# A change to a kernel

A Trainium2 kernel in Tile. Each change is traced through the code before it is run; then its result is given, and at the end why.

## The inputs

From the reference program:

~~~python
D_MODEL = 1024
BATCH = 1
SEQ = 2048
DEPTH = 1
GDN_HEADS = 8
GDN_HEAD_DIM = 128
GDN_WIDTH = GDN_HEADS * GDN_HEAD_DIM
GDN_CONV = 4
CHUNK = 64
CONV_WIDTH = 1024
SHORT_CONV = 3
MIX_WIDTH = GDN_WIDTH + CONV_WIDTH
EPS = 1e-6
PROJ_SPLITS = (
    3 * GDN_WIDTH,
    GDN_WIDTH,
    GDN_HEADS,
    GDN_HEADS,
    CONV_WIDTH,
    CONV_WIDTH,
    CONV_WIDTH,
    CONV_WIDTH,
)
PROJ_WIDTH = sum(PROJ_SPLITS)
kernel_name = "hybrid_gdn_shortconv_block"
_drawn_inputs = setup_inputs
def setup_inputs(seed: int = 0) -> dict:
    key = jax.random.key(seed)
    ks = jax.random.split(key, 12)
    f32 = jnp.float32
    x = jax.random.normal(ks[0], (BATCH, SEQ, D_MODEL), f32)
    norm_in_w = 1.0 + 0.02 * jax.random.normal(ks[1], (DEPTH, D_MODEL), f32)
    w_in = jax.random.normal(ks[2], (DEPTH, D_MODEL, PROJ_WIDTH), f32) * D_MODEL ** -0.5
    conv_qkv_w = jax.random.normal(ks[3], (DEPTH, GDN_CONV, 3 * GDN_WIDTH), f32) * GDN_CONV ** -0.5
    A_log = jnp.log(jax.random.uniform(ks[4], (DEPTH, GDN_HEADS), f32, minval=1.0, maxval=16.0))
    dt = jnp.exp(jax.random.uniform(ks[5], (DEPTH, GDN_HEADS), f32,
                                    minval=math.log(1e-3), maxval=math.log(1e-1)))
    dt_bias = dt + jnp.log(-jnp.expm1(-dt))
    gdn_norm_w = 1.0 + 0.02 * jax.random.normal(ks[6], (DEPTH, GDN_HEAD_DIM), f32)
    conv_w = jax.random.normal(ks[7], (DEPTH, SHORT_CONV, CONV_WIDTH), f32) * SHORT_CONV ** -0.5
    conv_b = 0.01 * jax.random.normal(ks[8], (DEPTH, CONV_WIDTH), f32)
    w_out = jax.random.normal(ks[9], (DEPTH, MIX_WIDTH, D_MODEL), f32) * MIX_WIDTH ** -0.5
    final_norm_w = 1.0 + 0.02 * jax.random.normal(ks[10], (D_MODEL,), f32)
    return {"x": x, "norm_in_w": norm_in_w, "w_in": w_in, "conv_qkv_w": conv_qkv_w,
            "A_log": A_log, "dt_bias": dt_bias, "gdn_norm_w": gdn_norm_w,
            "conv_w": conv_w, "conv_b": conv_b, "w_out": w_out,
            "final_norm_w": final_norm_w}
def setup_inputs(seed=0):
    import zlib
    import numpy as np
    out = dict(_drawn_inputs(seed))
    spreads = {}
    factors = {'norm_in_w': 2.811, 'gdn_norm_w': 7.763, 'conv_b': 8.0, 'final_norm_w': 2.923}
    for name, (base, spread) in spreads.items():
        noise = np.random.default_rng([zlib.crc32(name.encode()), seed]).standard_normal(out[name].shape)
        drawn = base * np.exp(spread * noise) if base else spread * noise
        out[name] = jnp.asarray(drawn.astype(out[name].dtype))
    for name, factor in factors.items():
        out[name] = (out[name] * factor).astype(out[name].dtype)
    return out
~~~

## The kernel

This version passes the check below.

~~~python
import math
from contextlib import ExitStack
import concourse.bass as bass
import concourse.tile as tile
from concourse import mybir
from concourse.masks import make_identity
from concourse._compat import with_exitstack
F32 = mybir.dt.float32
F32R = mybir.dt.float32r
F16 = mybir.dt.float16
I32 = mybir.dt.int32
AF = mybir.ActivationFunctionType
ALU = mybir.AluOpType
P = 128
EPS = 1e-6
NT4 = 6
SHIFT = (0, 3, 5)
PACE = 1.75
XL = (3, 3)
PAIR = (1,0)
END = (0,1)
WS = 4
NG = (2, 2)
TG = 2
WBEG = 2
PSUM = bass.MemoryType.PSUM
DRAM = bass.MemoryType.DRAM
@with_exitstack
def hybrid_layer_kernel(ctx, tc, x, norm_in_w, w_in, conv_qkv_w, A_log, dt_bias, gdn_norm_w,
                        conv_w, conv_b, w_out, final_norm_w, out):
    nc = tc.nc
    PE, ACT, DVE, POOL, SP = nc.tensor, nc.scalar, nc.vector, nc.gpsimd, nc.sync
    T, D = x.shape[-2], x.shape[-1]
    H = A_log.shape[-1]
    G = conv_b.shape[-1] // P
    KD = D // P
    HALF = T // 2
    BLK = min(512, HALF)
    NB = HALF // BLK
    NC = HALF // P
    CB = BLK // P
    KM = H + G
    NW = min(512, D)
    NN = D // NW
    R = H * NC
    xf = x[0]
    w_in, w_out = w_in[0], w_out[0]
    outf = out[0]
    w_in_v = w_in.rearrange("(k p) n -> p k n", p=P)
    w_out_v = w_out.rearrange("(k p) n -> p k n", p=P)
    colq, colk, colv, colz = 0, H * P, 2 * H * P, 3 * H * P
    colba = 4 * H * P
    colb = colba + 2 * H
    colc = colb + G * P
    colh = colc + G * P
    colzc = colh + G * P
    const = ctx.enter_context(tc.tile_pool(name="const", bufs=1))
    dram = ctx.enter_context(tc.tile_pool(name="dram", bufs=1, space=DRAM))
    psd = ctx.enter_context(tc.tile_pool(name="psd", bufs=2, space=PSUM))
    pst = ctx.enter_context(tc.tile_pool(name="pst", bufs=2, space=PSUM))
    psr = ctx.enter_context(tc.tile_pool(name="psr", bufs=2, space=PSUM))
    pso = ctx.enter_context(tc.tile_pool(name="pso", bufs=2, space=PSUM))
    def ps_dense():
        return psd.tile([P, 512], F32, tag="d", name="ps_d")
    def ps_t():
        return pst.tile([P, 512], F32, tag="t", name="ps_t")
    def ps_o():
        return pso.tile([P, 512], F32, tag="o", name="ps_o")
    def ps_r():
        return psr.tile([P, 512], F32, tag="r", name="ps_r")
    mixd = dram.tile([T // P, P, KM, P], F32, name="mixd")
    hp = ctx.enter_context(tc.tile_pool(name="hp", bufs=1))
    wst = ctx.enter_context(tc.tile_pool(name="wst", bufs=2))
    sm = ctx.enter_context(tc.tile_pool(name="sm", bufs=2))
    tp = ctx.enter_context(tc.tile_pool(name="tp", bufs=NT4))
    hd = ctx.enter_context(tc.tile_pool(name="hd", bufs=1))
    once = hd.tile([P, NC, P], F32, tag="vp", name="once")
    rows_a, rows_b, mid = once[:, 0, :], once[:, 1, :], once[:, 2, :]
    xt0 = []
    for i in range(0, CB, 2):
        x2 = hd.tile([P, 2, NC * P], F32, tag=("kq", "NA")[i // 2], name="x2", bufs=2)
        xt0 += [x2[:, 0, 0:D], x2[:, 1, 0:D]]
    raw0 = wst.tile([P, KD, P], F32, tag="wr", name="raw")
    nexpA = const.tile([P, H], F32, name="nexpA")
    dtb = const.tile([P, H], F32, name="dtb")
    n1, n2, n3 = 4 * 3 * H, 3 * G, G
    for i in range(CB):
        SP.dma_start(xt0[i], xf[i * P:(i + 1) * P, :])
        if i == 0:
            SP.dma_start(rows_b[0:KD, :], norm_in_w[0].rearrange("(t c) -> t c", c=P))
            SP.dma_start(rows_b[KD:KD + 1, :], gdn_norm_w)
    SP.dma_start(raw0, w_in_v[:, :, colk:colk + P])
    ident = const.tile([P, P], F32, name="ident")
    make_identity(nc, ident)
    ones = const.tile([P, P], F32, name="ones")
    POOL.memset(ones, 1.0)
    incl = const.tile([P, P], F32, name="incl")
    POOL.affine_select(out=incl, in_=ones, pattern=[[1, P]], compare_op=ALU.is_ge, fill=0.0,
                       base=0, channel_multiplier=-1)
    after = const.tile([P, P], F32, name="after")
    POOL.affine_select(out=after, in_=ones, pattern=[[-1, P]], compare_op=ALU.is_ge, fill=0.0,
                       base=-1, channel_multiplier=1)
    POOL.affine_select(out=mid, in_=ones, pattern=[[0, P]], compare_op=ALU.is_ge, fill=0.0,
                       base=P // 2 - 1, channel_multiplier=-1)
    cent = const.tile([P, P], F32, name="cent")
    DVE.tensor_tensor(cent, incl, mid, op=ALU.subtract)
    half_pow = const.tile([P, max(NC, 8)], F32, name="half_pow")
    POOL.memset(half_pow, 0.5)
    nhalf_pow = const.tile([P, max(NC, 8)], F32, name="nhalf_pow")
    POOL.memset(nhalf_pow, -0.5)
    cols_a = const.tile([P, P], F32, name="cols_a")
    cols_b = const.tile([P, KD + 1], F32, name="cols_b")
    pw = ps_t()
    PE.transpose(pw[:, 0:KD + 1], rows_b[0:KD + 1, :], ident[0:KD + 1, 0:KD + 1])
    DVE.tensor_copy(cols_b, pw[:, 0:KD + 1])
    expo = const.tile([P, 1], F32, name="expo")
    POOL.memset(expo, float("inf"))
    def pow2_below(out, sq, gain):
        r = sm.tile([P, 1], F32, tag="p2", name="p2")
        DVE.tensor_scalar(r, sq, 1e-30, None, op0=ALU.max)
        POOL.tensor_tensor(r, r, nhalf_pow[:, 0:1], op=ALU.pow)
        DVE.tensor_tensor(r.bitcast(I32), r.bitcast(I32), expo.bitcast(I32), op=ALU.bitwise_and)
        DVE.tensor_scalar(out, r, gain, None, op0=ALU.mult)
    cols_x = const.tile([P, KD], F32, name="cols_x")
    sx = const.tile([P, 1], F32, name="sx")
    isx = const.tile([P, 1], F32, name="isx")
    def scale_x():
        m = sm.tile([P, KD], F32, tag="m8", name="m8", bufs=1)
        DVE.tensor_tensor(m, cols_b[:, 0:KD], cols_b[:, 0:KD], op=ALU.mult)
        m1 = sm.tile([P, 1], F32, tag="m1", name="m1", bufs=1)
        DVE.tensor_reduce(m1, m, axis=mybir.AxisListType.X, op=ALU.max)
        pt = ps_t()
        PE.transpose(pt[0:1, 0:P], m1, ident)
        m2 = sm.tile([1, 1], F32, tag="m2", name="m2", bufs=1)
        DVE.tensor_reduce(m2, pt[0:1, 0:P], axis=mybir.AxisListType.X, op=ALU.max)
        pt = ps_t()
        PE.matmul(pt[:, 0:1], ones[0:1, :], m2, start=True, stop=True)
        pow2_below(sx, pt[:, 0:1], 256.0)
        DVE.reciprocal(isx, sx)
        DVE.tensor_scalar(cols_x, cols_b[:, 0:KD], sx, None, op0=ALU.mult)
    scale_x()
    def load_rows():
        SP.dma_start(nexpA, A_log.to_broadcast([P, H]))
        SP.dma_start(dtb, dt_bias.to_broadcast([P, H]))
        SP.dma_start(rows_a[0:n1, :], conv_qkv_w[0].rearrange("j (t c) -> (j t) c", c=P))
        SP.dma_start(rows_a[n1:n1 + n2, :], conv_w[0].rearrange("j (t c) -> (j t) c", c=P))
        SP.dma_start(rows_a[n1 + n2:n1 + n2 + n3, :], conv_b[0].rearrange("(t c) -> t c", c=P))
    def use_rows():
        n = n1 + n2 + n3
        pw = ps_t()
        PE.transpose(pw[:, 0:n], rows_a[0:n, :], ident[0:n, 0:n])
        DVE.tensor_copy(cols_a[:, 0:n], pw[:, 0:n])
        ACT.activation(nexpA, nexpA, AF.Exp)
        DVE.tensor_scalar(nexpA, nexpA, -1.0, None, op0=ALU.mult)
    def wq(j, t):
        i = j * 3 * H + t
        return cols_a[:, i:i + 1]
    def wc(j, t):
        i = n1 + j * G + t
        return cols_a[:, i:i + 1]
    def bc(t):
        i = n1 + n2 + t
        return cols_a[:, i:i + 1]
    gnw = cols_b[:, KD:KD + 1]
    fold = const.tile([P, P], F32, name="fold")
    DVE.tensor_tensor(fold[:, 0:32], ident[:, 0:32], ident[:, 32:64], op=ALU.add)
    DVE.tensor_tensor(fold[:, 0:32], fold[:, 0:32], ident[:, 64:96], op=ALU.add)
    DVE.tensor_tensor(fold[:, 0:32], fold[:, 0:32], ident[:, 96:128], op=ALU.add)
    for a in range(1, 4):
        DVE.tensor_copy(fold[:, a * 32:(a + 1) * 32], fold[:, 0:32])
    S_all = const.tile([P, H, P], F32, name="S_all")
    Wt = [const.tile([P, NC, P], F32, name=f"Wt{i}") for i in range(2)]
    for w in Wt:
        POOL.memset(w, 0.0)
    Vt = const.tile([P, NC, 64], F32, name="Vt")
    POOL.memset(Vt, 0.0)
    halo = const.tile([P, 3 * H, 3], F32, name="halo")
    POOL.memset(halo, 0.0)
    halo_c = const.tile([P, G, 2], F32, name="halo_c")
    POOL.memset(halo_c, 0.0)
    tasks = []
    clock = [0]
    done = set()
    def spawn(gen, wait=0):
        tasks.append([clock[0] + wait, gen])
    def slot():
        clock[0] += 1
        for t in list(tasks):
            if t[0] <= clock[0]:
                try:
                    t[0] = clock[0] + next(t[1])
                except StopIteration:
                    tasks.remove(t)
    def need(*keys):
        while not all(k in done for k in keys):
            yield 1
    held = []
    def hold():
        while held:
            yield 1
        held.append(1)
    live = [0]
    def room(n=1):
        while live[0] + n > NT4:
            yield 1
    def free4(n=1):
        live[0] -= n
    def t4(name):
        while live[0] >= NT4:
            slot()
        live[0] += 1
        return tp.tile([P, HALF + 3], F32, tag="t4", name=name)
    def sumsq(acc, src):
        junk = sm.tile([P, P], mybir.dt.bfloat16, tag="junk", name="junk")
        ACT.activation(junk, src, AF.Square, accum_out=acc)
    xs_all = [({}, {}), ({}, {})]
    def load_x(half, b):
        xt = []
        t0 = half * HALF + b * BLK
        if half == 0 and b == 0:
            xts[half, b] = xt0
            return
        if b == 0:
            for i in range(0, CB, 2):
                x2 = hd.tile([P, 2, NC * P], F32, tag=("kq", "NA")[i // 2], name="x2", bufs=2)
                xt += [x2[:, 0, 0:D], x2[:, 1, 0:D]]
            for i in range(CB):
                SP.dma_start(xt[i], xf[t0 + i * P:t0 + (i + 1) * P, :])
        else:
            for i in range(CB):
                yield from room()
                xt.append(t4("xx")[:, 0:D])
                SP.dma_start(xt[i], xf[t0 + i * P:t0 + (i + 1) * P, :])
        xts[half, b] = xt
    def norm_x(half, b):
        for xx in xts[half, b]:
            s2 = sm.tile([P, 2], F32, tag="s2", name="s2", bufs=4)
            nj = (D + 511) // 512
            if half == 0:
                junk = hd.tile([P, NC * P], F32, tag="E", name="junk")
                ACT.activation(junk[:, 0:D], xx, AF.Square, accum_out=s2[:, 0:1])
                nj = 0
            for j in range(nj):
                w = min(512, D - j * 512)
                junk = ps_t()
                ACT.activation(junk[:, 0:w], xx[:, j * 512:j * 512 + w], AF.Square,
                               accum_out=s2[:, j:j + 1])
            if half:
                yield NG[0]
            ss = s2[:, 0:1]
            if nj == 2:
                DVE.tensor_tensor(ss, ss, s2[:, 1:2], op=ALU.add)
            DVE.tensor_scalar(ss, ss, 1.0 / D, EPS, op0=ALU.mult, op1=ALU.add)
            rs = sm.tile([P, 1], F32, tag="rs", name="rs", bufs=4)
            POOL.tensor_tensor(rs, ss, nhalf_pow[:, 0:1], op=ALU.pow)
            if half:
                yield NG[1]
            DVE.tensor_scalar(xx, xx, rs, None, op0=ALU.mult)
    def put_x(half, b, k, pt):
        xh, xl = xs_all[half]
        hx = hp.tile([P, 2, BLK], F16, tag=f"x{k}_{b}", name="hx")
        hh, hl = hx[:, 0], hx[:, 1]
        ACT.activation(hh, pt[:, 0:BLK], AF.Copy, scale=cols_x[:, k:k + 1])
        DVE.scalar_tensor_tensor(hl, pt[:, 0:BLK], cols_x[:, k:k + 1], hh,
                                 op0=ALU.mult, op1=ALU.subtract)
        xh[k, b], xl[k, b] = hh, hl
    def trans_x(half, b):
        xt = xts.pop((half, b))
        for k in range(KD):
            pt = ps_t()
            for i in range(CB):
                PE.transpose(pt[:, i * P:(i + 1) * P], xt[i][:, k * P:(k + 1) * P], ident)
            put_x(half, b, k, pt)
            if k % TG == TG - 1:
                yield 1
        if b:
            free4(CB)
        done.add(("x", half, b))
    xts = {}
    def prep_x(half, b):
        if half and b == 0:
            yield from need(("rec", half * H - 2))
        yield from load_x(half, b)
        yield 2
        if half == 0:
            yield from need(("x", half, b - 1))
            yield 1
        yield from norm_x(half, b)
        if half == 0:
            yield 17
        else:
            if b:
                yield from need(("x", half, b - 1))
            yield from need(("free", half - 1, b))
        yield from trans_x(half, b)
    def first_x():
        for _ in load_x(0, 0):
            pass
        fetch(0)
        fetch(1)
        fetch(2)
        for i in range(2):
            for _ in norm_w(i):
                pass
        load_rows()
        pts = [(ps_dense, ps_t, ps_r, ps_o)[k // 2]() for k in range(KD)]
        for _ in norm_x(0, 0):
            pass
        for i, xx in enumerate(xts.pop((0, 0))):
            for k in range(KD):
                PE.transpose(pts[k][:, i * P:(i + 1) * P], xx[:, k * P:(k + 1) * P], ident)
        for _ in split(0):
            pass
        for k in range(KD):
            put_x(0, 0, k, pts[k])
        done.add(("x", 0, 0))
    raws, splits, scales = {}, {}, {}
    nscale = (4 * H + 4 * G) + 1
    wscale = const.tile([P, nscale, 2], F32, name="wscale")
    def norm_w(i):
        if i < len(cols) and cols[i][0] not in scales:
            n = len(scales)
            s_, inv = wscale[:, n, 0:1], wscale[:, n, 1:2]
            scales[cols[i][0]] = s_, inv
            ss = sm.tile([P, 1], F32, tag="wss", name="wss")
            junk = hp.tile([P, KD * P], mybir.dt.bfloat16, tag="r7", name="junk")
            ACT.activation(junk, raws[i].rearrange("p k c -> p (k c)"), AF.Square, accum_out=ss)
            yield 1
            pt = ps_t()
            PE.matmul(pt[:, 0:1], ones, ss, start=True, stop=True)
            pow2_below(s_, pt[:, 0:1], 8192.0)
            yield 1
            DVE.reciprocal(inv, s_)
            DVE.tensor_tensor(inv, inv, isx, op=ALU.mult)
    def fetch(i):
        if i < len(cols):
            col, ba = cols[i]
            if i == 0:
                raws[i] = raw0
                return
            raw = (hp.tile([P, KD, P], F32, tag="r0", name="raw") if i % 3 == 2 else
                   wst.tile([P, KD, P], F32, tag="wr", name="raw"))
            if ba:
                SP.dma_start(raw[:, :, 0:2 * H], w_in_v[:, :, colba:colba + 2 * H])
                POOL.memset(raw[:, :, 2 * H:P], 0.0)
            else:
                SP.dma_start(raw, w_in_v[:, :, col:col + P])
            raws[i] = raw
    def split(i):
        if i < len(cols):
            raw, (col, ba) = raws.pop(i), cols[i]
            s_ = scales[col][0]
            wh = wst.tile([P, KD, P], F16, tag="wl" if ba else "wh", name="wh")
            ACT.activation(wh, raw, AF.Copy, scale=s_)
            yield 1
            if i and cols[i - 1][1]:
                yield from need(("ba", i - 1))
            if ba:
                DVE.scalar_tensor_tensor(wh[:, :, 2 * H:4 * H], raw[:, :, 0:2 * H], s_,
                                         wh[:, :, 0:2 * H], op0=ALU.mult, op1=ALU.subtract)
                wl = None
            else:
                wl = wst.tile([P, KD, P], F16, tag="wl", name="wl")
                DVE.scalar_tensor_tensor(wl, raw, s_, wh, op0=ALU.mult, op1=ALU.subtract)
            splits[i] = (wh, wl, scales[col][1])
    cur = [0]
    def next_split():
        spawn(split(cur[0]), 1)
    def next_w(ahead=True):
        i = cur[0]
        cur[0] += 1
        while i not in splits:
            slot()
        w = splits.pop(i)
        fetch(i + 3)
        spawn(norm_w(i + 2), 2)
        if ahead:
            next_split()
        if i == len(cols) - 1:
            spawn(out_start())
        for b in range(NB):
            if i == ncol0 - XL[b]:
                spawn(prep_x(1, b))
        return w
    def dense(w, b, half):
        xh, xl = xs_all[half]
        wh, wl, inv = w
        while (0, b) not in xh:
            slot()
        ps = ps_dense()
        mm = []
        fr = not END[half] and (cur[0] == len(cols) or (half == 0 and cur[0] == ncol0))
        for k in range(KD):
            mm += [(wh, k, xh), (wh, k, xl)] + ([(wl, k, xh)] if wl is not None else [])
        for n, (w_, k, x_) in enumerate(mm):
            while (k, b) not in xh:
                slot()
            PE.matmul(ps[:, 0:BLK], w_[:, k, :], x_[k, b], start=n == 0, stop=n == len(mm) - 1)
            if n % 8 == 7 and n + 1 < len(mm):
                slot()
        if fr:
            done.add(("free", half, b))
        return ps[:, 0:BLK], inv
    def gates_block(half, w, b, rows):
        ps, inv = dense(w, b, half)
        ACT.activation(rows[0:4 * H, b * BLK:(b + 1) * BLK], ps[0:4 * H, :], AF.Copy, scale=inv[0:4 * H])
        slot()
    def gates_post(half, rows):
        pt = ps_t()
        for c in range(NC):
            PE.transpose(pt[:, c * 4 * H:(c + 1) * 4 * H], rows[0:4 * H, c * P:(c + 1) * P],
                         ident[0:4 * H, 0:4 * H])
        free4()
        ptv = pt[:, 0:NC * 4 * H].rearrange("p (c j) -> p c j", j=4 * H)
        lo = sm.tile([P, NC, 2 * H], F32, tag="lo", name="lo", bufs=1)
        DVE.tensor_copy(lo, ptv[:, :, 2 * H:4 * H])
        def small(name, bufs=1):
            return sm.tile([P, H, NC], F32, tag=name, name=name, bufs=bufs)
        tmp = sm.tile([P, 2 * H, NC], F32, tag="batmp", name="batmp", bufs=1)
        DVE.tensor_tensor(tmp.rearrange("p h c -> p c h"), ptv[:, :, 0:2 * H], lo, op=ALU.add)
        yield 1
        y = small("y")
        DVE.tensor_tensor(y, tmp[:, H:2 * H, :], dtb.unsqueeze(2).to_broadcast([P, H, NC]),
                          op=ALU.add)
        ab = small("ab")
        DVE.scalar_tensor_tensor(ab, y, -1.0, y, op0=ALU.mult, op1=ALU.max)
        beta = small("beta", 2)
        ACT.activation(beta, tmp[:, 0:H, :], AF.Exp, scale=-1.0)
        e = small("e")
        ACT.activation(e, ab, AF.Exp, scale=-1.0)
        yield 1
        DVE.tensor_scalar(ab, e, 2.0, None, op0=ALU.add)
        DVE.reciprocal(ab, ab)
        s = small("s")
        DVE.tensor_tensor(s, e, ab, op=ALU.mult)
        z = small("e")
        DVE.tensor_tensor(z, s, s, op=ALU.mult)
        p = small("poly")
        DVE.tensor_scalar(p, z, 1.0 / 15, 1.0 / 13, op0=ALU.mult, op1=ALU.add)
        yield 1
        for d in (11, 9, 7, 5, 3, 1):
            DVE.tensor_tensor(p, p, z, op=ALU.mult)
            DVE.tensor_scalar(p, p, 1.0 / d, None, op0=ALU.add)
        yield 1
        DVE.scalar_tensor_tensor(p, s, 2.0, p, op0=ALU.mult, op1=ALU.mult)
        DVE.scalar_tensor_tensor(p, y, 0.0, p, op0=ALU.max, op1=ALU.add)
        g = small("g")
        DVE.tensor_tensor(g, p, nexpA.unsqueeze(2).to_broadcast([P, H, NC]), op=ALU.mult)
        DVE.tensor_scalar(beta, beta, 1.0, None, op0=ALU.add)
        DVE.reciprocal(beta, beta)
        yield 1
        gv = g.rearrange("p h c -> p (h c)")
        yield from hold()
        pg = ps_t()
        for i, m in enumerate((incl, after, ones, cent)):
            PE.matmul(pg[:, i * R:(i + 1) * R], m, gv, start=True, stop=True)
        pr = pg[:, 4 * R:4 * R + 2 * P]
        PE.matmul(pr[0:R, 0:P], gv, cent, start=True, stop=True)
        PE.matmul(pr[0:R, P:2 * P], gv, incl, start=True, stop=True)
        yield 1
        dec = sm.tile([P, 3, H, NC], F32, tag="dec", name="dec")
        ACT.activation(dec.rearrange("p a h c -> p (a h c)"), pg[:, 0:3 * R], AF.Exp)
        ngc = small("ngc", 2)
        DVE.tensor_scalar(ngc.rearrange("p h c -> p (h c)"), pg[:, 3 * R:4 * R], -1.0, None,
                          op0=ALU.mult)
        grow = sm.tile([R, 2, P], F32, tag="grow", name="grow", bufs=1)
        DVE.tensor_copy(grow[:, 0, :], pr[0:R, 0:P])
        ACT.activation(grow[:, 1, :], pr[0:R, P:2 * P], AF.Exp)
        held.clear()
        yield 1
        gd = dram.tile([2, H, NC, P], F32, tag=f"gd{half}", name="gd")
        SP.dma_start(gd.rearrange("a h c i -> (h c) a i"), grow)
        gts[half] = (beta, dec, ngc, gd)
        done.add(("g", half))
    gts = {}
    def conv_post(half, h, t, raw, which, st):
        if half == 0:
            DVE.tensor_copy(halo[:, t, :], raw[:, HALF:HALF + 3])
        yield from room()
        acc = t4("cacc")[:, 0:HALF]
        DVE.tensor_scalar(acc, raw[:, 3:3 + HALF], wq(3, t), None, op0=ALU.mult)
        yield 1
        for j in (2, 1, 0):
            DVE.scalar_tensor_tensor(acc, raw[:, j:j + HALF], wq(j, t), acc,
                                     op0=ALU.mult, op1=ALU.add)
            if j == 0:
                free4()
            yield 1
        if which != "v":
            free4()
        if which == "v":
            ACT.activation(acc, acc, AF.Silu)
            st["v"] = acc
        else:
            ACT.activation(st["kq"][:, :, 0 if which == "k" else 1, :],
                           acc.rearrange("p (c i) -> p c i", i=P), AF.Silu)
        done.add((which, half, h))
    def conv_evac(half, t, raw, b, ps):
        if b == 0:
            raw[0] = t4("craw")
            if half == 0:
                DVE.memset(raw[0][:, 0:3], 0.0)
            else:
                DVE.tensor_copy(raw[0][:, 0:3], halo[:, t, :])
        ps, inv = ps
        ACT.activation(raw[0][:, 3 + b * BLK:3 + (b + 1) * BLK], ps, AF.Copy, scale=inv)
        slot()
    def conv_heads(half, h, whiches, st):
        ts = [{"k": H + h, "q": h, "v": 2 * H + h}[w] for w in whiches]
        raws_ = [[None] for _ in whiches]
        ws = [next_w(i == 0) for i in range(len(whiches))]
        for b in range(NB):
            for i, which in enumerate(whiches):
                ps = dense(ws[i], b, half)
                if i == 0 and b == NB - 1:
                    next_split()
                conv_evac(half, ts[i], raws_[i], b, ps)
                if b == NB - 1:
                    spawn(conv_post(half, h, ts[i], raws_[i][0], which, st), 0)
    def gates(half):
        wg = next_w()
        ig = cur[0] - 1
        rows = t4("rows")
        for b in range(NB):
            gates_block(half, wg, b, rows)
        done.add(("ba", ig))
        spawn(gates_post(half, rows), 1)
    def conv_head(half, h, which, st):
        t = {"k": H + h, "q": h, "v": 2 * H + h}[which]
        w = next_w()
        raw = [None]
        if which == "k" and h == 0:
            wg = next_w()
            ig = cur[0] - 1
        for b in range(NB):
            if which == "k" and h == 0 and b:
                gates_block(half, wg, b, rows)
                if b == NB - 1:
                    done.add(("ba", ig))
                    spawn(gates_post(half, rows), 1)
            conv_evac(half, t, raw, b, dense(w, b, half))
            if which == "k" and h == 0 and b == 0:
                rows = t4("rows")
                gates_block(half, wg, b, rows)
        spawn(conv_post(half, h, t, raw[0], which, st), 0)
    def wait_for(*keys):
        while not all(k in done for k in keys):
            slot()
    def head(half, h):
        idx = half * H + h
        if idx >= 2:
            wait_for(("rec", idx - 2))
        st = sts[h] = {"kq": hd.tile([P, NC, 2, P], F32, tag="kq", name="kq", bufs=2)}
        if h == 0 and PAIR[half]:
            conv_heads(half, h, "kq", st)
            gates(half)
        else:
            conv_head(half, h, "k", st)
        spawn(gdn(half, h, st), 1)
    def qvhead(half, h):
        if h or not PAIR[half]:
            conv_head(half, h, "q", sts[h])
        conv_head(half, h, "v", sts[h])
    def zhead(half, h, st):
        idx = half * H + h
        if idx:
            wait_for(*[("on", idx - 1, b) for b in range(NB)], ("mix", idx - 1))
        zs = hd.tile([P, HALF], F32, tag="zs", name="zs")
        w = next_w()
        for b in range(NB):
            ps, inv = dense(w, b, half)
            ACT.activation(zs[:, b * BLK:(b + 1) * BLK], ps, AF.Silu, scale=inv)
            slot()
        st["z"] = zs
        done.add(("z", half, h))
    def gdn(half, h, st):
        idx = half * H + h
        yield from need(("g", half))
        if idx:
            yield from need(("na", idx - 1))
        kq = st["kq"]
        beta, dec, ngc, gd = gts[half]
        E = hd.tile([P, NC, P], F32, tag="E", name="E")
        SP.dma_start(E, gd[0, h:h + 1].to_broadcast([P, NC, P]))
        yield 2
        POOL.affine_select(out=E, in_=E, pattern=[[0, NC], [1, P]], compare_op=ALU.is_ge,
                           fill=-1e30, base=0, channel_multiplier=-1)
        yield from need(("k", half, h))
        yield 1
        kss = sm.tile([P, NC], F32, tag="kss", name="kss")
        qss = sm.tile([P, 4 * NC], F32, tag="qss", name="qss")
        kst = hd.tile([P, NC, P], F32, tag="kst", name="kst", bufs=2)
        cj = sm.tile([P, NC], F32, tag="cj", name="cj")
        ce = sm.tile([P, NC], F32, tag="ce", name="ce")
        rn = sm.tile([P, NC], F32, tag="rn", name="rn")
        for b in range(NB):
            sl = slice(b * CB, (b + 1) * CB)
            yield from hold()
            pk = ps_t()
            for i in range(CB):
                PE.transpose(pk[:, i * P:(i + 1) * P], kq[:, b * CB + i, 0, :], ident)
            for i in range(CB):
                c = b * CB + i
                sumsq(kss[:, c:c + 1], pk[:, i * P:(i + 1) * P])
            yield 1
            DVE.tensor_scalar(rn[:, sl], kss[:, sl], EPS, None, op0=ALU.add)
            DVE.reciprocal(cj[:, sl], rn[:, sl])
            DVE.tensor_tensor(cj[:, sl], cj[:, sl], beta[:, h, sl], op=ALU.mult)
            DVE.tensor_tensor(ce[:, sl], cj[:, sl], dec[:, 1, h, sl], op=ALU.mult)
            DVE.tensor_tensor(kst[:, sl, :], pk[:, 0:BLK].rearrange("p (c i) -> p c i", i=P),
                              ce[:, sl].unsqueeze(2).to_broadcast([P, CB, P]), op=ALU.mult)
            held.clear()
            yield 2
        for c in range(NC):
            ACT.activation(E[:, c, :], E[:, c, :], AF.Exp, bias=ngc[:, h, c:c + 1])
            if c % 4 == 3:
                yield 1
        POOL.tensor_tensor(rn, rn, half_pow[:, 0:NC], op=ALU.pow)
        yield from need(("q", half, h))
        yield 1
        NA = hd.tile([P, NC, 2, P], F32, tag="NA", name="NA", bufs=2)
        for c0 in range(0, NC, 2):
            pq = ps_t()
            for i in range(2):
                c = c0 + i
                PE.matmul(pq[:, i * 256:(i + 1) * 256], kq[:, c, 0, :],
                          kq[:, c].rearrange("p a i -> p (a i)"), start=True, stop=True)
            for i in range(2):
                c = c0 + i
                DVE.scalar_tensor_tensor(
                    NA[:, c], pq[:, i * 256:(i + 1) * 256].rearrange("p (a i) -> p a i", a=2),
                    cj[:, c:c + 1], E[:, c, :].unsqueeze(1).to_broadcast([P, 2, P]),
                    op0=ALU.mult, op1=ALU.mult)
            yield 1
        done.add(("na", idx))
        if idx:
            yield from need(("w", idx - 1))
        nd = dram.tile([4, NC, 32, 32], F32, tag="nd", name="nd", bufs=2)
        for a in range(4):
            r0 = a * 32
            SP.dma_start(nd[a].rearrange("c r x -> r c x"), NA[r0:r0 + 32, :, 0, r0:r0 + 32])
        yield 1
        npart = 4 * NC
        nb = hd.tile([npart, 32, 32], F32, tag="nb", name="nb")
        SP.dma_start(nb.rearrange("p r x -> p (r x)"), nd.rearrange("a c r x -> (a c) (r x)"))
        W = Wt[idx % 2]
        spawn(invert(nb, W, ("w", idx)), WBEG)
        if idx:
            yield from need(("rec", idx - 1))
        qs = hd.tile([P, NC, P], F32, tag="qs", name="qs")
        SP.dma_start(qs, gd[1, h:h + 1].to_broadcast([P, NC, P]))
        vp = hd.tile([P, NC, P], F32, tag="vp", name="vp")
        DVE.transpose(vp, kq[:, :, 1, :])
        ACT.activation(vp, vp, AF.Square)
        yield 1
        DVE.tensor_reduce(qss, vp.rearrange("p c (a i) -> p (c a) i", i=32), axis=mybir.AxisListType.X, op=ALU.add)
        yield from need(("v", half, h))
        yield 2
        vT = st["v"]
        for b in range(NB):
            sl = slice(b * CB, (b + 1) * CB)
            pv = ps_t()
            for i in range(CB):
                c = b * CB + i
                PE.transpose(pv[:, i * P:(i + 1) * P], vT[:, c * P:(c + 1) * P], ident)
            DVE.tensor_tensor(vp[:, sl, :], pv[:, 0:BLK].rearrange("p (c i) -> p c i", i=P),
                              rn[:, sl].unsqueeze(2).to_broadcast([P, CB, P]), op=ALU.mult)
            yield 1
        free4()
        DVE.tensor_tensor(qs, qs, kq[:, :, 1, :], op=ALU.mult)
        yield from need(("w", idx))
        V = Vt
        for a, q0 in ((0, 0), (2, 0), (1, 32)):
            r0 = a * 32
            DVE.transpose(V[r0:r0 + 32, :, q0:q0 + 32], W[r0:r0 + 32, :, r0:r0 + 32])
        yield 1
        Q = hd.tile([P, NC, 64], F32, tag="Q", name="Q")
        N1 = NC * 32
        pqs = {}
        for a in (0, 2):
            p0, p1 = a * 32, a * 32 + 32
            pq = pqs[a] = ps_t()
            for c in range(NC):
                PE.matmul(pq[p1:p1 + 32, c * 32:(c + 1) * 32], NA[p0:p0 + 32, c, 0, p1:p1 + 32],
                          V[p0:p0 + 32, c, 0:32], start=True, stop=True)
            ACT.activation(Q[p1:p1 + 32, :, 0:32],
                           pq[p1:p1 + 32, 0:N1].rearrange("p (c i) -> p c i", i=32), AF.Copy)
        yield 1
        for a in (0, 2):
            p0, p1 = a * 32, a * 32 + 32
            pq = ps_t()
            for c in range(NC):
                PE.matmul(pq[p0:p0 + 32, c * 32:(c + 1) * 32], Q[p1:p1 + 32, c, 0:32],
                          W[p1:p1 + 32, c, p1:p1 + 32], start=True, stop=True)
                if a == 0:
                    PE.matmul(pq[p1:p1 + 32, c * 32:(c + 1) * 32], W[p1:p1 + 32, c, p1:p1 + 32],
                              Q[p1:p1 + 32, c, 0:32], start=True, stop=True)
            DVE.tensor_copy(W[p0:p0 + 32, :, p1:p1 + 32],
                            pq[p0:p0 + 32, 0:N1].rearrange("p (c i) -> p c i", i=32))
            if a == 0:
                ACT.activation(V[p1:p1 + 32, :, 0:32],
                               pq[p1:p1 + 32, 0:N1].rearrange("p (c i) -> p c i", i=32), AF.Copy)
        yield 1
        pq = ps_t()
        for c in range(NC):
            PE.matmul(pq[64:128, c * 64:(c + 1) * 64], NA[0:64, c, 0, 64:128], V[0:64, c, :],
                      start=True, stop=True)
        ACT.activation(Q[64:128], pq[64:128, 0:NC * 64].rearrange("p (c i) -> p c i", i=64), AF.Copy)
        yield 1
        pq = ps_t()
        for c in range(NC):
            PE.matmul(pq[0:64, c * 64:(c + 1) * 64], Q[64:128, c, :], W[64:128, c, 64:128],
                      start=True, stop=True)
        DVE.tensor_copy(W[0:64, :, 64:128], pq[0:64, 0:NC * 64].rearrange("p (c i) -> p c i", i=64))
        yield 1
        S = S_all[:, h, :]
        for b in range(NB):
            po = pso.tile([P, CB, P], F32, tag="o", name="po")
            for i in range(CB):
                c = b * CB + i
                first = half == 0 and c == 0
                r = sm.tile([P, P], F32, tag="r", name="r")
                if first:
                    DVE.tensor_scalar(r, vp[:, c, :], -1.0, None, op0=ALU.mult)
                else:
                    pa = ps_r()
                    PE.matmul(pa[:, 0:P], kq[:, c, 0, :], S, start=True, stop=True)
                    DVE.scalar_tensor_tensor(r, pa[:, 0:P], dec[:, 0, h, c:c + 1], vp[:, c, :],
                                             op0=ALU.mult, op1=ALU.subtract)
                    PE.matmul(po[:, i, :], S, qs[:, c, :], start=True, stop=False)
                yield 1
                pu = ps_r()
                PE.matmul(pu[:, 0:P], W[:, c, :], r, start=True, stop=True)
                u = sm.tile([P, P], F32, tag="u", name="u")
                ACT.activation(u, pu[:, 0:P], AF.Copy)
                yield 1
                pe = ps_r()
                PE.matmul(pe[:, 0:P], kst[:, c, :], u, start=True, stop=True)
                if first:
                    DVE.tensor_copy(S, pe[:, 0:P])
                else:
                    DVE.scalar_tensor_tensor(S, S, dec[:, 2, h, c:c + 1], pe[:, 0:P],
                                             op0=ALU.mult, op1=ALU.add)
                PE.matmul(po[:, i, :], u, NA[:, c, 1, :], start=first, stop=True)
                yield 1
            if b == NB - 1:
                done.add(("rec", idx))
            spawn(gdn_post(half, h, b, po, qss, st), 1)
    def gdn_post(half, h, b, po, qss, st):
        idx = half * H + h
        nq = CB * 4
        sl = slice(b * nq, (b + 1) * nq)
        osq = hd.tile([P, nq, 32], F32, tag="osq", name="osq")
        on = hd.tile([P, nq, 32], F32, tag="on", name="on")
        pov = po.rearrange("p c (a i) -> p (c a) i", i=32)
        ACT.activation(osq, pov, AF.Square)
        yield 2
        DVE.transpose(on, osq)
        op = sm.tile([P, nq], F32, tag="op", name="op")
        DVE.tensor_reduce(op, on, axis=mybir.AxisListType.X, op=ALU.add)
        DVE.scalar_tensor_tensor(op, qss[:, sl], EPS * P * P, op, op0=ALU.mult, op1=ALU.add)
        yield 2
        pt = ps_t()
        PE.matmul(pt[:, 0:nq], fold, op, start=True, stop=True)
        oss = sm.tile([P, nq], F32, tag="oss", name="oss")
        DVE.tensor_scalar(oss, pt[:, 0:nq], 1.0 / P, EPS * EPS * P, op0=ALU.mult, op1=ALU.add)
        POOL.tensor_tensor(oss, oss, nhalf_pow[:, 0:1].to_broadcast([P, nq]), op=ALU.pow)
        yield 7
        DVE.transpose(osq, oss.unsqueeze(2).to_broadcast([P, nq, 32]))
        DVE.tensor_tensor(on, pov, osq, op=ALU.mult)
        done.add(("on", idx, b))
        yield from need(("z", half, h))
        yield 2
        zs = st["z"]
        zb = zs[:, b * BLK:(b + 1) * BLK]
        DVE.scalar_tensor_tensor(zb, on.rearrange("p a i -> p (a i)"), gnw, zb, op0=ALU.mult, op1=ALU.mult)
        yield 2
        t0 = half * NC + b * CB
        SP.dma_start(mixd[t0:t0 + CB, :, h, :].rearrange("t p i -> p t i"),
                     zb.rearrange("p (t i) -> p t i", i=P))
        if b == NB - 1:
            done.add(("mix", idx))
    def invert(nb, W, key):
        npart = 4 * NC
        tmp = hd.tile([npart, 16 * 16], F32, tag="nbt", name="nbt")
        cost = 0.0
        for m in range(30, 0, -1):
            n = 31 - m
            tv = tmp[:, 0:m * n].rearrange("p (r x) -> p r x", x=n)
            POOL.tensor_tensor(tv, nb[:, 0:m, m:m + 1].to_broadcast([npart, m, n]),
                               nb[:, m:m + 1, m + 1:32].to_broadcast([npart, m, n]), op=ALU.mult)
            POOL.tensor_tensor(nb[:, 0:m, m + 1:32], nb[:, 0:m, m + 1:32], tv, op=ALU.subtract)
            cost += 5.0e-3 * m * n + 0.2
            if cost > PACE:
                cost -= PACE
                yield 1
        POOL.memset(nb.rearrange("p r x -> p (r x)")[:, 0:1024:33], -1.0)
        wd = dram.tile([4, NC, 32, 32], F32, tag="wd", name="wd", bufs=2)
        yield 2
        SP.dma_start(wd.rearrange("a c r x -> (a c) (r x)"), nb.rearrange("p r x -> p (r x)"))
        yield 1
        for a in range(4):
            r0 = a * 32
            SP.dma_start(W[r0:r0 + 32, :, r0:r0 + 32], wd[a].rearrange("c r x -> r c x"))
        yield 3
        done.add(key)
    cst = {}
    def conv_a(half, g):
        cs = t4("cs")
        w = next_w()
        for b in range(NB):
            ps, inv = dense(w, b, half)
            ACT.activation(cs[:, b * BLK:(b + 1) * BLK], ps, AF.Copy, scale=inv)
            slot()
        w = next_w()
        pp = t4("pp")
        if half == 0:
            DVE.memset(pp[:, 0:2], 0.0)
        else:
            DVE.tensor_copy(pp[:, 0:2], halo_c[:, g, :])
        for b in range(NB):
            ps, inv = dense(w, b, half)
            DVE.scalar_tensor_tensor(pp[:, 2 + b * BLK:2 + (b + 1) * BLK], ps, inv,
                                     cs[:, b * BLK:(b + 1) * BLK], op0=ALU.mult, op1=ALU.mult)
            slot()
        y = cst[g] = t4("yy")[:, 0:HALF]
        def taps():
            if half == 0:
                DVE.tensor_copy(halo_c[:, g, :], pp[:, HALF:HALF + 2])
            DVE.tensor_scalar(y, pp[:, 2:2 + HALF], wc(2, g), bc(g), op0=ALU.mult, op1=ALU.add)
            for j in (1, 0):
                yield 1
                DVE.scalar_tensor_tensor(y, pp[:, j:j + HALF], wc(j, g), y,
                                         op0=ALU.mult, op1=ALU.add)
            free4(2)
            done.add(("y", half, g))
        spawn(taps())
    def conv_b_(half, g, last):
        y = cst[g]
        def gate(b, ps):
            while ("y", half, g) not in done:
                slot()
            ps, inv = ps
            DVE.scalar_tensor_tensor(y[:, b * BLK:(b + 1) * BLK], ps, inv,
                                     y[:, b * BLK:(b + 1) * BLK], op0=ALU.mult, op1=ALU.mult)
            slot()
        def silu(b, ps):
            ps, inv = ps
            ACT.activation(zc[:, b * BLK:(b + 1) * BLK], ps, AF.Silu, scale=inv)
            slot()
        if last:
            zc = t4("zc")[:, 0:HALF]
        w = next_w()
        if last:
            w2 = next_w(False)
            for b in range(NB):
                ps = dense(w, b, half)
                if b == NB - 1:
                    next_split()
                gate(b, ps)
                ps = dense(w2, b, half)
                done.add(("free", half, b))
                silu(b, ps)
        else:
            for b in range(NB):
                gate(b, dense(w, b, half))
            w = next_w()
            zc = t4("zc")[:, 0:HALF]
            for b in range(NB):
                silu(b, dense(w, b, half))
        def fin():
            DVE.tensor_tensor(y, y, zc, op=ALU.mult)
            yield 9
            SP.dma_start(mixd[half * NC:(half + 1) * NC, :, H + g, :].rearrange("t p i -> p t i"),
                         y.rearrange("p (t i) -> p t i", i=P))
            free4(2)
        spawn(fin())
    NT = T // P
    KH = KM // 2
    NPR = NT // 2
    hptag = [(f"r{i}",) for i in range(1, 8)]
    hptag += [(f"x{k}_{b}", f"x{k + 1}_{b}") for b in range(NB) for k in range(0, KD, 2)] + [("r0",)]
    assert NW <= BLK and KM <= len(hptag) and KM <= 2 * NC and KM % 2 == 0 and NT % 2 == 0
    wtile, wraw, mixs, mraw, part = {}, {}, {}, {}, {}
    stat = const.tile([P, NN, NT], F32, name="stat")
    wseq = [(n, k) for n in range(NN) for k in range(0, KM, 2)]
    jobs = [(n, t) for n in range(NN) for t in range(NT)]
    resbuf = {}
    def load_wo(i):
        if i < len(wseq):
            n, k = wseq[i]
            if i % 4 < 2:
                raw = wst.tile([P, KD, P], F32, tag="wr", name="wor").rearrange("p k c -> p (k c)")
            else:
                raw = wst.tile([P, KD, P], F32, tag="wh", name="wor").rearrange("p k c -> p (k c)")
            raw = raw[:, 0:2 * NW].rearrange("p (k c) -> p k c", k=2)
            SP.dma_start(raw, w_out_v[:, k:k + 2, n * NW:(n + 1) * NW])
            wraw[i] = raw
    wi = [0, 0]
    def split_wo():
        i, s_ = divmod(wi[0], 2)
        wi[0] += 1
        n, k = wseq[i]
        k += s_
        raw = wraw[i][:, s_, :]
        if len(hptag[k]) == 1:
            ab = hp.tile([P, 2, NW], F32R, tag=hptag[k][0], name="wo")
            a, b = ab[:, 0], ab[:, 1]
        else:
            a, b = [hp.tile([P, NW], F32R, tag=t, name="wo1") for t in hptag[k]]
        ACT.activation(a, raw, AF.Copy)
        DVE.tensor_tensor(b, raw, a, op=ALU.subtract)
        wtile[n, k] = (a, b)
        if s_ == 1:
            load_wo(i + 4)
    def load_mix(j, h):
        if j < len(jobs):
            yield from room()
            mr = t4("mr")[:, 0:KH * P].rearrange("p (k i) -> p k i", i=P)
            SP.dma_start(mr, mixd[jobs[j][1], :, h * KH:(h + 1) * KH, :])
            mraw[j, h] = mr
    def split_mix(j, h):
        if j < len(jobs):
            mm = hd.tile([P, 2, KH, P], F32R, tag=("kq", "NA")[h], name="mm", bufs=2)
            mr = mraw.pop((j, h))
            ACT.activation(mm[:, 0], mr, AF.Copy)
            yield 1
            DVE.tensor_tensor(mm[:, 1], mr, mm[:, 0], op=ALU.subtract)
            free4()
            mixs[j, h] = mm
            yield from load_mix(j + 2, h)
    def load_res(j):
        if j < len(jobs):
            n, t = jobs[j]
            if n < NN - 1:
                key = t // 2
                if key not in resbuf:
                    tg = ("E", "qs", "vp", "kst", "kst", "zs", "wl", "wl")[key]
                    if tg == "zs":
                        rt = hd.tile([P, HALF], F32, tag="zs", name="res")
                    elif tg == "wl":
                        rt = wst.tile([P, KD, P], F32, tag=tg, name="res")
                        rt = rt.rearrange("p a b -> p (a b)")
                    else:
                        rt = hd.tile([P, NC, P], F32, tag=tg, name="res", bufs=2 if tg == "kst" else 1)
                        rt = rt.rearrange("p a b -> p (a b)")
                    resbuf[key] = rt
                xx = resbuf[key][:, (t % 2) * NW:(t % 2 + 1) * NW]
            else:
                xx = hd.tile([P, NW], F32, tag=("on", "Q", "nb")[t % 3], name="xo")
            SP.dma_start(xx, xf[t * P:(t + 1) * P, n * NW:(n + 1) * NW])
            part[t, n] = xx
    def finish(j, ps):
        n, t = jobs[j]
        xx = part[t, n]
        DVE.tensor_tensor(xx, ps, xx, op=ALU.add)
        yield 1
        junk = ps_t()[:, 0:NW]
        ACT.activation(junk, xx, AF.Square, accum_out=stat[:, n, t:t + 1])
        if n < NN - 1:
            load_res(j + 2)
            return
        yield 1
        ss = stat[:, 0, t:t + 1]
        for m in range(1, NN):
            DVE.tensor_tensor(ss, ss, stat[:, m, t:t + 1], op=ALU.add)
        DVE.tensor_scalar(ss, ss, 1.0 / D, EPS, op0=ALU.mult, op1=ALU.add)
        POOL.tensor_tensor(ss, ss, nhalf_pow[:, 0:1], op=ALU.pow)
        yield 1
        for m in range(NN):
            xx = part[t, m]
            DVE.scalar_tensor_tensor(xx, xx, ss, fnw[:, m * NW:(m + 1) * NW],
                                     op0=ALU.mult, op1=ALU.mult)
            SP.dma_start(outf[t * P:(t + 1) * P, m * NW:(m + 1) * NW], xx)
        load_res(j + 2)
    def mix1():
        yield from split_mix(0, 1)
        yield from split_mix(1, 1)
    def out_start():
        load_wo(0)
        load_wo(1)
        yield from load_mix(0, 0)
        yield from load_mix(1, 0)
        yield from load_mix(0, 1)
        yield from load_mix(1, 1)
        yield 2
        yield from need(("rec", 2 * H - 2))
        yield from split_mix(0, 0)
        yield from need(("free", 1, 0), ("rec", 2 * H - 1))
        yield from split_mix(1, 0)
        for i in range(WS):
            split_wo()
            yield 1
        done.add("mix0")
    plan = []
    for half in range(2):
        convs = [(f, half, g) for g in range(G) for f in ("ca", "cb")]
        for i in range(H):
            plan.append(("k", half, i))
            plan.append(("qv", half, i))
            if i:
                plan.append(("z", half, i - 1))
            n = 1 if (half == 1 and i in SHIFT) or (half == 0 and i == H - 1 and END[0]) else 2
            plan += convs[:n]
            convs = convs[n:]
        if END[half]:
            plan += convs[:-1]
            plan.append(("z", half, H - 1))
            plan += convs[-1:]
        else:
            plan.append(("z", half, H - 1))
            plan += convs
    cols = []
    for kind, half, i in plan:
        if kind == "k":
            cols.append((colk + i * P, False))
            if i == 0:
                cols += [(colq, False), (colba, True)] if PAIR[half] else [(colba, True)]
        elif kind == "qv":
            cols += [(c + i * P, False) for c in ((colq, colv) if i or not PAIR[half] else (colv,))]
        elif kind == "z":
            cols.append((colz + i * P, False))
        elif kind == "ca":
            cols += [(c + i * P, False) for c in (colc, colh)]
        elif kind == "cb":
            cols += [(c + i * P, False) for c in (colb, colzc)]
        if half == 0:
            ncol0 = len(cols)
    first_x()
    spawn(prep_x(0, 1))
    slot()
    def rows_task():
        yield 2
        use_rows()
    spawn(rows_task())
    sts = {}
    for n, (kind, half, i) in enumerate(plan):
        if kind == "k":
            head(half, i)
        elif kind == "qv":
            qvhead(half, i)
        elif kind == "z":
            zhead(half, i, sts[i])
        elif kind == "ca":
            conv_a(half, i)
        elif kind == "cb":
            conv_b_(half, i, END[half] and (n + 1 == len(plan) or plan[n + 1][1] != half))
    wait_for("mix0")
    load_wo(2)
    load_wo(3)
    load_res(0)
    load_res(1)
    for pr in range(len(jobs) // 2):
        j0, j1 = 2 * pr, 2 * pr + 1
        n = jobs[j0][0]
        if pr == 1:
            fnw = t4("fnw")[:, 0:D]
            SP.dma_start(fnw, final_norm_w.rearrange("(a d) -> a d", a=1).to_broadcast([P, D]))
        pool = (ps_dense, ps_r)[pr % 2]
        pss = [pool()[:, 0:NW], pool()[:, 0:NW]]
        last = pr % NPR == NPR - 1
        for k in range(KM):
            while (n, k) not in wtile or (pr % NPR == 0 and n == 0 and k + 2 < KM and (n, k + 2) not in wtile):
                split_wo()
            h, kk = divmod(k, KH)
            while (j0, h) not in mixs or (j1, h) not in mixs:
                slot()
            def mm3(j, ps, k):
                mm = mixs[j, k // KH]
                kk = k % KH
                wh, wl = wtile[n, k]
                PE.matmul(ps, mm[:, 0, kk, :], wh, start=k == 0, stop=False)
                PE.matmul(ps, mm[:, 0, kk, :], wl, start=False, stop=False)
                PE.matmul(ps, mm[:, 1, kk, :], wh, start=False, stop=k == KM - 1)
            mm3(j0, pss[0], k)
            if pr < len(jobs) // 2 - 1:
                mm3(j1, pss[1], k)
            if last and n < NN - 1:
                split_wo()
            if k == 1:
                if pr == 0:
                    spawn(mix1())
                else:
                    spawn(split_mix(j0, 1), 1)
                    spawn(split_mix(j1, 1), 2)
            if k == KH + 1:
                spawn(split_mix(j0 + 2, 0), 1)
                spawn(split_mix(j1 + 2, 0), 2)
            slot()
        spawn(finish(j0, pss[0]), 1)
        if pr == len(jobs) // 2 - 1:
            for k in range(KM):
                mm3(j1, pss[1], k)
                slot()
        spawn(finish(j1, pss[1]), 2)
    while tasks:
        slot()
    keep_order(tc)
def keep_order(tc):
    last = {}
    dep = mybir.DependencyInfo(mybir.DependencyClass.NoSync, mybir.DependencyReason.DATA)
    E = mybir.EngineType
    for i in list(tc.nc.cur_bb.bb.instructions):
        if i.engine in (E.PE, E.Activation, E.DVE, E.Pool, E.SP):
            if i.engine in last:
                tc.add_manual_dep(i, last[i.engine].name, dep, reason="order")
            last[i.engine] = i
_INS = ["x", "norm_in_w", "w_in", "conv_qkv_w", "A_log", "dt_bias", "gdn_norm_w", "conv_w", "conv_b",
        "w_out", "final_norm_w"]
def kernel(**inputs):
    import numpy as _np
    import concourse.bacc as _bacc
    import concourse.tile as _tile
    from concourse import mybir as _mybir
    from concourse.bass_utils import run_bass_kernel_spmd as _run
    nc = _bacc.Bacc("TRN2", target_bir_lowering=False, num_devices=1)
    arrays, args = {}, []
    for name in _INS:
        a = _np.ascontiguousarray(inputs[name])
        arrays[f"in_{name}_dram"] = a
        args.append(nc.dram_tensor(f"in_{name}_dram", a.shape, _mybir.dt.from_np(a.dtype),
                                   kind="ExternalInput").ap())
    shape = inputs["x"].shape
    args.append(nc.dram_tensor("out_0_dram", shape, _mybir.dt.from_np(_np.dtype("float32")),
                               kind="ExternalOutput").ap())
    with _tile.TileContext(nc) as tc:
        hybrid_layer_kernel(tc, *args)
    r = _run(nc, [arrays], core_ids=[0])
    return r.results[0]["out_0_dram"]
~~~

## The check

Each version is built for the chip and then run in the instruction-level simulator with its race detector on. The run must end, and the outputs must be finite and agree with the reference within bounds. A version can fail by a data race, a semaphore race, a deadlock, NaN or inf, wrong values, a read of memory that it has not written, or a refusal by the build. The simulator fills memory that was never written with NaN and refuses most reads of bytes that still belong to an earlier tile. Tile gives a tile its slot at its first write; tiles of one tag take their slots in the order in which the code first writes them, while other ready work may be reordered; a deadlock over slots is found when the kernel is built. The race detector takes semaphore waits and drains, with what follows from them, as order. Queue order serves between TensorE's matmuls and transposes, except in the row-tile case below; on another engine it does not order a compute instruction's write after an earlier compute instruction's read, whatever the distance. It also counts as data races, when nothing orders them, two engines on one PSUM bank and 32-partition quadrant, reads included; two matmuls from different row tiles of one tiling mode into one bank and quadrant; and two Pool instructions in which different Q7 cores both read or both write the same 16 partitions, the cores being counted from each operand's start partition. A wait on an engine's compute instruction covers its earlier compute instructions. Most reads of SBUF or PSUM bytes last written under another tensor's name are refused, padding included.

## Change 1, to the kernel above

~~~diff
--- before.py
+++ after.py
@@ -299,9 +299,6 @@
         fetch(0)
         fetch(1)
         fetch(2)
-        for i in range(2):
-            for _ in norm_w(i):
-                pass
         load_rows()
         pts = [(ps_dense, ps_t, ps_r, ps_o)[k // 2]() for k in range(KD)]
         for _ in norm_x(0, 0):
@@ -309,11 +306,14 @@
         for i, xx in enumerate(xts.pop((0, 0))):
             for k in range(KD):
                 PE.transpose(pts[k][:, i * P:(i + 1) * P], xx[:, k * P:(k + 1) * P], ident)
+        for _ in norm_w(0):
+            pass
         for _ in split(0):
             pass
         for k in range(KD):
             put_x(0, 0, k, pts[k])
         done.add(("x", 0, 0))
+        spawn(norm_w(1))
     raws, splits, scales = {}, {}, {}
     nscale = (4 * H + 4 * G) + 1
     wscale = const.tile([P, nscale, 2], F32, name="wscale")
@@ -332,6 +332,7 @@
             yield 1
             DVE.reciprocal(inv, s_)
             DVE.tensor_tensor(inv, inv, isx, op=ALU.mult)
+            done.add(("scale", cols[i][0]))
     def fetch(i):
         if i < len(cols):
             col, ba = cols[i]
@@ -348,6 +349,7 @@
             raws[i] = raw
     def split(i):
         if i < len(cols):
+            yield from need(("scale", cols[i][0]))
             raw, (col, ba) = raws.pop(i), cols[i]
             s_ = scales[col][0]
             wh = wst.tile([P, KD, P], F16, tag="wl" if ba else "wh", name="wh")
~~~

### Trace

1. Hunks in order.
 - `first_x`, upper: the loop running `norm_w(0)` and `norm_w(1)` before `load_rows()` is removed. It touched `wss`, the `r7` junk, one `ps_t()` tile each, `p2` and `wscale` columns.
 - `first_x`, lower: `norm_w(0)` now runs after the 32 transposes into `pts` and before `split(0)`; `spawn(norm_w(1))` follows `put_x`.
 - `norm_w`: adds `done.add(("scale", cols[i][0]))` at its end.
 - `split`: adds `yield from need(("scale", cols[i][0]))` at its start.
 No shape, pool or `bufs` changes.

2. The flags. Could `split(0)`, drained by `for _ in split(0): pass`, spin for ever on `need`? `need` loops while its key is absent, and a drained generator never calls `slot()`. However, `for _ in norm_w(0): pass` runs to its end first: `scales` is empty at that time, `cols[0][0] = colk` is not in it, and the last line adds `("scale", colk)`. The loop condition is false at once. Closed.

3. Later indices. `cols[1]` is `(colq, False)` and `cols[2]` is `(colba, True)`, since `PAIR[0]` is 1. `next_w` for i=0 spawns `norm_w(2)` with wait 2 and `split(1)` with wait 1. `split(1)` now yields until the spawned `norm_w(1)` finishes. `raws[1]` is still present then, because the `pop` sits after the `need`. For second-half columns `norm_w` does nothing, but the key holds only the column number, so it was added in the first half. `n = len(scales)` gives 0, 1, 2, in the same order as before. No generator hang in tracing.

4. Operands of the moved `norm_w(0)`. `raws[0]` is `raw0`, loaded by `SP.dma_start(raw0, ...)`. `isx` is written by `scale_x()`, which runs far earlier. `ones`, `nhalf_pow` and `expo` are written by their POOL memsets. The junk under `r7` has one buffer, whose first user is this instruction. Every read has a writer before it; the operands close.

5. PSUM slots for the moved matmul. `pts = [(ps_dense, ps_t, ps_r, ps_o)[k // 2]() for k in range(KD)]` with KD = 8 makes k=0,1 tag `d`, k=2,3 tag `t`, k=4,5 tag `r`, k=6,7 tag `o`. Each pool has `bufs=2`, so 2+2+2+2 = 8 tiles. The Trainium skill's PSUM page gives 8 banks per partition, so all are in use. A tile takes its slot at its first write: in the transpose loop at i=0, `pts[2]` and `pts[3]` take both `t` slots; i=1 to 3 add to the same tiles.
 After i=3, k=7, `norm_w(0)` traces `pt = ps_t()` and `PE.matmul(pt[:, 0:1], ones, ss, start=True, stop=True)`. This is the third live tile of tag `t`. Who frees a slot?

6. Accessors of `pts[2]`: four transposes, then in `put_x(0, 0, 2, pts[2])` the `ACT.activation(hh, pt[:, 0:BLK], ...)` and the `DVE.scalar_tensor_tensor(hl, pt[:, 0:BLK], ...)`. The release depends on all of them. `pts[3]` is the same with k=3. Both `put_x` calls are traced after `norm_w(0)` and `split(0)`.

7. Could the scheduler run `put_x` ahead of the waiting matmul, as other ready work? `keep_order(tc)` walks the instructions and calls `tc.add_manual_dep(i, last[i.engine].name, ...)` for PE, Activation, DVE, Pool and SP, so each engine keeps traced order. On ACT the order is: `norm_w(0)`'s Square, `split(0)`'s `ACT.activation(wh, raw, AF.Copy, scale=s_)`, then `put_x` k=0, 1, 2.
 The `split(0)` activation reads `s_`, which `pow2_below(s_, pt[:, 0:1], 8192.0)` writes from the very `pt` of the moved matmul.
 The ring: matmul waits for a `t` slot; the slot waits for `put_x` k=2 (or 3); that ACT instruction waits behind `split(0)`'s activation; that waits for `s_`; `s_` waits for the matmul.
 DVE closes a second ring: `pow2_below`'s `DVE.tensor_scalar(r, sq, ...)` is traced ahead of `put_x`'s `scalar_tensor_tensor` and reads the same `pt`.

8. Was the ring absent before? With the old position, `norm_w(0)` and `norm_w(1)` took and released `t` tiles before any transpose into `pts`, and between the transposes and `put_x` only `split(0)` ran, which uses no PSUM. `norm_x(0, 0)` sets `nj = 0` for half 0, so it takes no `ps_t` either. The old order had no such wait.

9. The spawned `norm_w(1)`. It begins at the first `slot()`, after all `put_x` calls, so its `ps_t()` would find slots that earlier work frees. Its `r7` junk follows the first one's. Nothing wrong arises from it.

10. Weighing. The flags, operands and later column indices hold. The third `t` tile is written while both `t` slots belong to `pts[2]` and `pts[3]`, and their only remaining readers sit behind consumers of that third tile on ACT and DVE. The ring depends on no timing: `keep_order` fixes it on every schedule, and no data reaches the simulator before the slot allocation is settled. The forecast is a deadlock over slots, found at build.

Verdict before the run: it deadlocks (chance of passing: 2 in 100).

### Result

The version deadlocked.

~~~text
DeadlockException: Deadlock detected!
Tile ps_t_247 (needed by I-248, InstMatmult from kernel.py::330) is waiting for a slot of tag 't' of pool 'pst' (bufs=2); all of that tag's slots are held by ps_t_178, ps_t_179.
Tile raw_296 (needed by I-297, InstDMACopy from kernel.py::348) is waiting for a slot of tag 'wr' of pool 'wst' (bufs=2); all of that tag's slots are held by raw_166, raw_91.
If the tiles on a line above must be live at the same time, raise bufs= for their tag or give some of them another tag.
  line 1128, in kernel: with _tile.TileContext(nc) as tc:
~~~

## Trying a fix

Steps 5 to 7 found this ring. `ps_t_247`, for matmul I-248, waits on `ps_t_178` and `ps_t_179`, which are `pts[2]` and `pts[3]`. The `raw_296` line follows: `raw_91`, read by `split(0)`, stays held. `put_x` needs no weight scale, so it can precede `norm_w(0)`.

~~~diff
--- before.py
+++ after.py
@@ -307,10 +307,10 @@
             for k in range(KD):
                 PE.transpose(pts[k][:, i * P:(i + 1) * P], xx[:, k * P:(k + 1) * P], ident)
+        for k in range(KD):
+            put_x(0, 0, k, pts[k])
         for _ in norm_w(0):
             pass
         for _ in split(0):
             pass
-        for k in range(KD):
-            put_x(0, 0, k, pts[k])
         done.add(("x", 0, 0))
         spawn(norm_w(1))
~~~

The readers of `pts[2]` and `pts[3]` now stand ahead of the Square, the scale and the split on ACT and DVE, so the third `t` tile gets a slot. `split(0)` then completes and frees `raw0` for `fetch(3)`. No tile or byte is added. The remaining risk is a fault hidden behind the first one, in the spawned `norm_w(1)` or the gated splits; their flags and raw tiles trace clean, so a pass is likely. Chance of passing: 94 in 100.

The patched version passed the check.

The pass confirms that the ring is gone and that the check finds no second fault behind it, in the spawned `norm_w(1)` or the gated splits. The patch cures the fault; it was not run on a chip. It gives up the place of `norm_w(0)` and `split(0)` ahead of the eight `put_x` calls, which now precede them on ACT and DVE. Running `norm_w(0)` just before the transposes would, by the code, also break the ring.

## Why change 1 failed

The rule that decides the case is Tile's: a slot is released only after all accessors of its tile, so those accessors must not stand, in a pinned engine order, behind a consumer of the tile that waits for the slot.

Before the change, `norm_w(0)` and `norm_w(1)` were traced ahead of the transposes, and only `split(0)`, which takes no PSUM tile, stood between the transposes and `put_x`.

On a chip. The build stops while the instructions are being ordered, so no program exists and nothing reaches a chip.

The trace in hindsight. Steps 5 to 7 decided it, and they hold.

The trace did not foresee the `wr` line. It is not a second fault of its own, as the patched version leaves the fetches alone and passes.

To carry over. When a block that takes a tile from a pool is moved in code whose per-engine order is pinned, count the live tiles of that tag at the new place. If they fill its slots, check that the remaining accessors of the tile whose slot is to be freed do not wait, directly or through the pinned order of an engine, for the first write of the new tile.
